# A change to a kernel

A Trainium2 kernel in raw Bass. Each change is traced through the code before it is run; then its result is given, and at the end why.

## The inputs

From the reference program:

~~~python
D_MODEL = 1024
BATCH = 1
SEQ = 512
DEPTH = 1
ATTN_HEAD_DIM = 64
ATTN_WIDTH = D_MODEL // 2
ATTN_HEADS = ATTN_WIDTH // ATTN_HEAD_DIM
GLA_HEADS = 4
GLA_VAL_WIDTH = D_MODEL // 2
GLA_KEY_WIDTH = GLA_VAL_WIDTH // 2
GLA_DK = GLA_KEY_WIDTH // GLA_HEADS
GLA_DV = GLA_VAL_WIDTH // GLA_HEADS
GLA_GATE_RANK = 16
GLA_TAU = 16.0
GLA_CHUNK = 64
MIX_WIDTH = ATTN_WIDTH + GLA_VAL_WIDTH
IN_SPLITS = (ATTN_WIDTH, ATTN_WIDTH, ATTN_WIDTH,
             GLA_KEY_WIDTH, GLA_KEY_WIDTH, GLA_VAL_WIDTH, GLA_VAL_WIDTH, 2 * GLA_GATE_RANK)
IN_WIDTH = sum(IN_SPLITS)
DILATED_BRANCHES = ((128, 1), (512, 4), (2048, 16))
HALF_SPAN = 64
T5_BUCKETS = 32
T5_MAX_DISTANCE = 1024
NEG_INF = -1e30
N_EXPERTS = 32
TOP_K = 4
D_FF = D_MODEL
SWIGLU_LIMIT = 7.0
SWIGLU_ALPHA = 1.702
MOE_BLOCK = 128
NORM_EPS = 1e-5
kernel_name = "hybrid_dilated_attn_gla_moe_encoder"
_drawn_inputs = setup_inputs
def setup_inputs(seed: int = 0) -> dict:
    key = jax.random.key(seed)
    ks = jax.random.split(key, 20)
    f32 = jnp.float32
    nrm = lambda k, shape, s: jax.random.normal(k, shape, f32) * s
    return {
        "x": nrm(ks[0], (BATCH, SEQ, D_MODEL), 1.0),
        "norm1_g": 1.0 + nrm(ks[1], (DEPTH, D_MODEL), 0.02),
        "w_in": nrm(ks[2], (DEPTH, D_MODEL, IN_WIDTH), D_MODEL ** -0.5),
        "rel_bias": nrm(ks[3], (T5_BUCKETS, ATTN_HEADS), 0.5),
        "gla_wg_fwd": nrm(ks[4], (DEPTH, GLA_GATE_RANK, GLA_KEY_WIDTH), GLA_GATE_RANK ** -0.5),
        "gla_bg_fwd": nrm(ks[5], (DEPTH, GLA_KEY_WIDTH), 0.1),
        "gla_wg_bwd": nrm(ks[6], (DEPTH, GLA_GATE_RANK, GLA_KEY_WIDTH), GLA_GATE_RANK ** -0.5),
        "gla_bg_bwd": nrm(ks[7], (DEPTH, GLA_KEY_WIDTH), 0.1),
        "gla_norm_g": 1.0 + nrm(ks[8], (DEPTH, GLA_VAL_WIDTH), 0.02),
        "w_out": nrm(ks[9], (DEPTH, MIX_WIDTH, D_MODEL), MIX_WIDTH ** -0.5),
        "norm2_g": 1.0 + nrm(ks[10], (DEPTH, D_MODEL), 0.02),
        "router_w": nrm(ks[11], (DEPTH, D_MODEL, N_EXPERTS), D_MODEL ** -0.5),
        "router_b": nrm(ks[12], (DEPTH, N_EXPERTS), 0.01),
        "moe_w1": nrm(ks[13], (DEPTH, N_EXPERTS, D_MODEL, 2 * D_FF), D_MODEL ** -0.5),
        "moe_b1": nrm(ks[14], (DEPTH, N_EXPERTS, 2 * D_FF), 0.01),
        "moe_w2": nrm(ks[15], (DEPTH, N_EXPERTS, D_FF, D_MODEL), D_FF ** -0.5),
        "moe_b2": nrm(ks[16], (DEPTH, N_EXPERTS, D_MODEL), 0.01),
        "final_g": 1.0 + nrm(ks[17], (D_MODEL,), 0.02),
    }
def setup_inputs(seed=0):
    import zlib
    import numpy as np
    out = dict(_drawn_inputs(seed))
    spreads = {}
    factors = {'moe_b1': 8.0, 'moe_b2': 8.0, 'final_g': 2.874}
    for name, (base, spread) in spreads.items():
        noise = np.random.default_rng([zlib.crc32(name.encode()), seed]).standard_normal(out[name].shape)
        drawn = base * np.exp(spread * noise) if base else spread * noise
        out[name] = __import__('jax').numpy.asarray(drawn.astype(out[name].dtype))
    for name, factor in factors.items():
        out[name] = (out[name] * factor).astype(out[name].dtype)
    return out
~~~

## The kernel

This version passes the check below. Parts that the changes do not touch are left out, as marked.

~~~python
from contextlib import ExitStack
import numpy as np
import concourse.bass as bass
from concourse import mybir
F32 = mybir.dt.float32
I32 = mybir.dt.int32
U32 = mybir.dt.uint32
ALU = mybir.AluOpType
ACT = mybir.ActivationFunctionType
AX = mybir.AxisListType
P = 128
D, SEQ = 1024, 512
NT, NK = SEQ // P, D // P
# ... lines 14 to 22 left out
E, TOPK, FF = 32, 4, 1024
NF = FF // P
LIMIT, ALPHA = 7.0, 1.702
SLOTS = 96
GR = 32
NG = SLOTS // GR
NJ = P // GR
THR = (SEQ - 1) // SLOTS
MAXO = SEQ * TOPK // (SLOTS + 1)
HALF = (MAXO + 1) // 2
OV_COLS = E * THR
COLS = E + OV_COLS + 1
PAD = 4096
NEG = -1e30
REL = 1024
TW = SEQ + 3 * P
CI, CU, CO, CIO = 0, 128, 256, 384
CTH = CIO + SLOTS
CTK = CTH + THR
CJ = CTK + NT
NCF = CJ + 1
V1, V2, VB, VG, NV = 0, 8, 16, 20, 24
def shape_constants():
# ... lines 46 to 50 left out
    cf[:, CIO:CTH] = np.arange(SLOTS)
    cf[:, CTH:CTK] = SLOTS * np.arange(1, THR + 1)
    cf[:, CTK:CJ] = NJ * (P * np.arange(NT)[None, :] + p[:, None] - PAD)
    cf[:, CJ] = NJ * PAD + p // GR
# ... lines 55 to 71 left out
    oh[33, 0:SEQ] = NJ * (np.arange(SEQ) - PAD)
# ... lines 73 to 75 left out
def pre_jobs():
# ... lines 77 to 93 left out
    for t in range(NT):
        jobs += [(("at", t, par), "v") for par in range(2)] + [(("go", t), "v")]
# ... lines 96 to 113 left out
    late += [(("xT", NT - 1, 1), "v"), (("lg", NT - 1), "v"), (("rank", NT - 1), "v"), (("total",), "v")]
# ... lines 115 to 117 left out
    jobs += [(("tab",), "v", 7)] + [(name, "v", (ring + n) % 7) for n, name in enumerate((("x0", 0), ("x0", 1), ("rep",)))]
    return jobs
def encoder_block(nc, x, norm1_g, norm2_g, bg_f, bg_b, gla_g, w_in, rel_bias, wg_f, wg_b, w_out, router_w, router_b,
                  w1, b1, w2, b2, final_g, const_f, const_late, const_i, const_rel, out):
    ctx = ExitStack()
    def sem(name):
        return ctx.enter_context(nc.semaphore(name))
    SIZE = 53208
    RING = 40960
    mem = ctx.enter_context(nc.sbuf_tensor("mem", [P, SIZE], F32))
    def view(at, *shape, parts=P, dt=F32):
        n = int(np.prod(shape))
        assert at + n <= SIZE
        a = mem[0:parts, at:at + n]
        if dt is not F32:
            a = a.bitcast(dt)
        if len(shape) == 2:
            a = a.rearrange("p (a b) -> p a b", a=shape[0])
        if len(shape) == 3:
            a = a.rearrange("p (a b c) -> p a b c", a=shape[0], b=shape[1])
        if len(shape) == 4:
            a = a.rearrange("p (a b c d) -> p a b c d", a=shape[0], b=shape[1], c=shape[2])
        return a
# ... lines 141 to 151 left out
    QD, KD, KS = view(o_qd, 4, 512), view(o_kd, 4, 512), view(o_ks, 4, 512)
    RELF, OH = view(o_kd, REL, parts=HA), view(o_kd + REL, REL, parts=33)
    VRW, RX = view(o_ks, P, parts=NV), view(o_ks + P, HA, parts=33)
    GQ, GK = view(o_gqk, 2, SEQ), view(o_gqk + 1024, 2, SEQ)
    KN = view(o_gqk, 4, NT, P)
    GO = view(o_gqk, NT, 512)
    MIX = view(o_ks, 2, NT, NK // 2, P)
    gA, gB = view(o_ga, 4, 512), view(o_gb, 4, 512)
    ST = view(o_ga, 4, NCH, DV)
    GV = view(o_gv, NT, 512)
    gT_, AB = view(o_gt, 4, 512), view(o_gt, 4, 512)
    WO = view(32768, NK, D)
    LP = [view((wC, wD, wA, wC)[h // 2] + 2048 * (h % 2), NT, SEQ) for h in range(HA)]
    PT = [view((wA, wC, wD, wA)[h // 2] + 2048 * (h % 2), NT, SEQ) for h in range(HA)]
    at = o_qd
    def take(n):
        nonlocal at
        at += n
# ... lines 170 to 176 stand in the diff
    LG = view(take(E), E)
    OHV = view(take(TOPK * E), TOPK, E)
    MSEL = view(take(NT * E), NT, E)
    MSUM = [view(take(E), E) for _ in range(2)]
    JUNK2 = view(take(512), 512)
    FST, RK = view(take(TOPK), TOPK), view(take(1), 1)
    assert at <= o_ks, at
    X = view(RING, NT, D)
    o_l = RING
    HB = view(o_l, NG, 2 * FF // NJ)
    SGM = view(o_l + 1536, NG, FF // NJ)
    ACTV = view(o_l + 2304, NG, FF // NJ)
    YB = view(o_l + 2304, NG, D // NJ)
    ATT = view(o_l + 3072, NG, NF, GR)
    o_t = RING + 4096
    TB = view(o_t, 4, TW)
    JUNK = view(o_t, D)
    HN = [view(o_t + D * q, D) for q in range(2)]
    HT = [view(o_t + 2048 + NK * P * q, NK, P) for q in range(2)]
    XG = view(o_t, NG, D // NJ)
# ... lines 197 to 202 stand in the diff
    CMP = view(take(E * THR), E, THR)
    NB, BE = view(take(E), E), view(take(E), E)
    PAIR = view(take(HALF), HALF, parts=GR)
    BLK = view(take(2), 2, parts=GR)
    PN, PN2, PNE, PNL, FULL, FULL2, FIRST, SHIFT = (view(take(1), 1, parts=GR) for _ in range(8))
# ... lines 208 to 215 stand in the diff
    assert at <= o_t + 4 * TW + 2048, at
    at = o_t + 4 * TW + 2048
    o_av = o_t + 4 * TW
    AV = view(o_av, NT, 512)
    MSK = view(o_av, 2, 512)
    o_wg, o_zt, o_gz = take(512), take(512), take(256)
    WGt, ZT = view(o_wg, 2, 256), view(o_zt, SEQ)
    win["gz"] = view(o_gz, NK, 32)
    SQT = view(o_zt, SEQ)
    G2Q = view(o_zt, D // NJ)
    B1Q, B1T = view(o_wg, 2 * FF // NJ), view(o_zt, 2 * FF // NJ)
    B2Q, B2T = view(o_gz, D // NJ), view(o_t + 1536, D // NJ)
    CF = view(take(NCF), NCF)
    o_ci = take(2 * P)
    CIt = view(o_ci, 2 * P, dt=I32)
    VT = view(take(NV), NV)
    EG = view(take(32), 4, NCH)
    ssq = view(take(NT * 2), NT, 2)
# ... lines 234 to 248 left out
    assert at <= SIZE, at
    at = o_ci
# ... lines 251 to 255 left out
    EMAP = view(take(64), 64, parts=1, dt=I32)
    CMAP = view(take(64), 64, parts=1, dt=I32)
    PAIRS = view(take(3), 3, parts=1, dt=I32)
    assert at <= o_ci + 2 * P, at
# ... lines 260 to 263 left out
    ident = CF[:, CI:CI + P]
    ones = CF[:, CO:CO + P]
    above = CF[:, CU:CU + P]
    thr = CF[:, CTH:CTH + THR].unsqueeze(1)
# ... lines 268 to 273 left out
    tab_d = nc.dram_tensor("tab_d", [SLOTS * OV_COLS, 2], I32)
    jobs = pre_jobs()
    index = {name: j for j, (name, _, _) in enumerate(jobs)}
    emptied, before = [], []
# ... lines 278 to 283 left out
    bank_full = sem("bank_full")
    bank_empty = {"v": sem("bank_empty_v"), "a": sem("bank_empty_a")}
    def bank_of(name):
        return bank[jobs[index[name]][2]]
    def wait_empty(eng, *names):
        most = {}
        for n in names:
            j = index[n]
            most[jobs[j][1]] = max(most.get(jobs[j][1], 0), emptied[j])
        for e, v in most.items():
            eng.wait_ge(bank_empty[e], v)
    def wait_full(eng, name):
        eng.wait_ge(bank_full, index[name] + 1)
    s_ident, s_const, s_vec, s_oh, s_rel, s_wg = (sem(n) for n in (
        "ident_loaded", "const_loaded", "vec_loaded", "onehot_loaded", "relbias_loaded", "gatew_loaded"))
    s_x = [sem(f"x{t}_loaded") for t in range(NT)]
    s_win = {k: sem(f"win_{k}_loaded") for k in ("gqk", "gz", "gv", "go", "aq", "ak", "av")}
    s_relst, s_wo, s_rw = sem("rel_stored"), sem("wout_loaded"), sem("router_loaded")
    s_tb = [sem(f"toeplitz{i}_loaded") for i in range(4)]
    s_ms = sem("pool_memset")
    ch_v, ch_a = sem("vector_chain"), sem("scalar_chain")
    s_var, s_sq, s_sd = sem("variance_ready"), sem("squares_summed"), sem("root_taken")
    s_xn = sem("x_normalized")
    s_ln, s_b, s_gd, s_ex, s_k = (sem(n) for n in (
        "gate_log_ready", "decay_sum_ready", "decay_rest_ready", "decay_exp_ready", "decayed_ready"))
    s_sig0 = sem("out_gate_sigmoid")
    s_zero = sem("score_buffer_zero")
    s_os = sem("gla_out_ready")
    s_neg, s_p, s_rd, s_pn = (sem(n) for n in (
        "row_max_ready", "probs_ready", "denominators_inverted", "probs_normalized"))
    s_rs = sem("inverse_root_ready")
    s_rwg = sem("router_scaled")
    s_hx, s_hn, s_hst = sem("x_by_norm2_ready"), sem("h_ready"), [sem(f"h{t}_stored") for t in range(NT)]
    s_dt, s_exg, s_exr = sem("choices_ready"), sem("top_logits_ready"), sem("top_exp_ready")
    s_rhs, s_tabm = sem("table_operands_ready"), sem("table_tile_added")
    s_tabr, s_acc0 = sem("table_ready"), sem("residual_stored")
    s_emap, s_cmap, s_pay = sem("block_count_ready"), sem("block_maps_ready"), sem("overflow_entries_ready")
    s_tz, s_ov, s_ovl = sem("overflow_table_zero"), sem("overflow_stored"), sem("overflow_loaded")
    s_w1 = [[sem(f"w1_{'ab'[q]}{k}_loaded") for k in range(NK // 2)] for q in range(2)]
    s_w2 = [sem(f"w2_half{f}_loaded") for f in range(2)]
    s_used = sem("weight_slot_used")
    s_idx, s_gath, s_yst = sem("indices_copied"), sem("tokens_gathered"), sem("y_added")
    s_xt = sem("xt_ready")
    s_oh0, s_g2q = sem("first_onehot_ready"), sem("norm2_quarters_loaded")
    s_b1, s_b1p = sem("b1_loaded"), sem("b1_spread")
    s_hf, s_sig, s_act = sem("hidden_full"), sem("sigmoid_ready"), sem("act_ready")
    s_gi, s_gc, s_si = sem("glu_input_ready"), sem("gates_copied"), sem("rows_ready")
    s_at, s_yf, s_yn = sem("act_t_ready"), sem("y_full"), sem("y_ready")
    s_b2, s_b2p, s_yb = sem("b2_loaded"), sem("b2_spread"), sem("y_with_b2_ready")
    s_yl = [sem(f"sum{t}_loaded") for t in range(NT)]
    s_fin, s_out, s_fg, s_sum = sem("final_ready"), sem("out_stored"), sem("final_g_loaded"), sem("final_root_inverted")
    s_row, s_vl, s_ohl = sem("token_row_loaded"), sem("last_tokens_copied"), sem("last_onehot_ready")
    s_add, s_tot = sem("last_block_turned"), sem("total_ready")
    USES = NK // 2 + 2
    LATE = 3
    LAST = ((2, 3, 4, 5), (6, 7, 0, 1), (6, 7, 0, 1), (2, 3, 4, 5))
# ... lines 340 to 346 stand in the diff
        for t in range(NT):
            sp.dma_start(X[:, t, :], x[t * P:(t + 1) * P, :]).then_inc(s_x[t], 16)
        wv = w_in.rearrange("(k p) n -> p k n", p=P)
        def load_win(name, off, w=512):
            sp.dma_start(win[name], wv[:, :, off:off + w]).then_inc(s_win[name], 16)
        load_win("gqk", OFF_GQK)
        sp.dma_start(OH, const_rel[0:33, :]).then_inc(s_oh, 16)
        load_win("gz", OFF_GZ, 32)
        load_win("aq", OFF_AQ)
        sp.dma_start(CF[:, P:NCF], const_f[:, P:NCF]).then_inc(s_const, 16)
        sp.dma_start(CIt, const_i).then_inc(s_const, 16)
        load_win("ak", OFF_AK)
        load_win("gv", OFF_GV)
        wait_full(sp, ("gqk", 3))
        load_win("av", OFF_AV)
        wait_full(sp, ("aq", 3))
        load_win("go", OFF_GO)
# ... lines 364 to 370 stand in the diff
            sp.dma_start(W1[q][:, 2 * k:2 * k + 2, :],
                         w1[e].rearrange("(p k) n -> p k n", k=NK)[:, 2 * k:2 * k + 2, :]).then_inc(s_w1[q][k], 16)
        def static_w2(f, e):
            sp.dma_start(W2[:, 4 * f:4 * f + 4, :],
                         w2[e].rearrange("(p f) n -> p f n", f=NF)[:, 4 * f:4 * f + 4, :]).then_inc(s_w2[f], 16)
        wait_full(sp, ("pv", NP - 1))
        for k in range(NK // 2):
            static_w1(0, k, 0)
        static_w1(1, 0, 1)
        wait_full(sp, ("gT", HG - 1))
        static_w1(1, 1, 1)
        for j in range(NJ):
            sp.dma_start(G2Q[GR * j:GR * (j + 1), :], bass.AP(norm2_g.tensor, j * (D // NJ), [[0, GR], [1, D // NJ]])).then_inc(s_g2q, 16)
        sp.wait_ge(s_tz, 16)
        sp.dma_start(B1Q[::GR, :], b1[0, :].rearrange("(j n) -> j n", j=NJ)).then_inc(s_b1, 16)
        sp.dma_start(B2Q[::GR, :], b2[0, :].rearrange("(j n) -> j n", j=NJ)).then_inc(s_b2, 16)
        rows = sum_d.ap().rearrange("(t p j) n -> t p (j n)", p=P, j=NJ)
        for t in range(NT):
            wait_full(sp, ("wo", t, 1))
            quarter = slice(512 * t, 512 * (t + 1))
            sp.dma_start(W1[1][:, NK - 2:NK, quarter],
                         w1[1].rearrange("(p k) n -> p k n", k=NK)[:, NK - 2:NK, quarter]).then_inc(s_w1[1][NK // 2 - 1], 16)
            if t == NT - 1:
                static_w2(0, 0)
            sp.wait_ge(s_hn, t + 1)
# ... lines 396 to 407 stand in the diff
                         w1[bass.ds(e, 1), :, :].rearrange("e (p k) n -> (e p) k n", k=NK)[:, 2 * k:2 * k + 2, :]
                         ).then_inc(s_w1[q][k], 16)
        def load_w2(f, e):
            sp.dma_start(W2[:, 4 * f:4 * f + 4, :],
                         w2[bass.ds(e, 1), :, :].rearrange("e (p f) n -> (e p) f n", f=NF)[:, 4 * f:4 * f + 4, :]
                         ).then_inc(s_w2[f], 16)
        def reload(i, q, place):
            e1 = sp.value_load(EMAP[0:1, bass.ds(2 * i + (q + 1), 1)], min_val=0, max_val=E - 1)
            e2 = sp.value_load(EMAP[0:1, bass.ds(2 * i + (q + 2), 1)], min_val=0, max_val=E - 1)
            for k in range(NK // 2 + 1):
                if k == place:
                    for f in range(2):
                        sp.wait_ge(s_used, 2 * USES * i + (USES * q + NK // 2 + f + 1))
                        load_w2(f, e1)
                if k < NK // 2:
                    if k < place:
                        sp.wait_ge(s_used, 2 * USES * i + (USES * q + k + 1))
                    load_w1(q, k, e2)
        early = loaded(sp, N_EARLY)
# ... lines 427 to 432 stand in the diff
        sp.wait_ge(s_used, 2 * USES * pairs + NK // 2)
        sp.dma_start(ROW, bass.AP(const_rel.tensor, 33 * REL, [[0, P], [1, SEQ]])).then_inc(s_row, 16)
        sp.dma_start(FG, bass.AP(final_g.tensor, 0, [[0, P], [1, D]])).then_inc(s_fg, 16)
        e1 = sp.value_load(EMAP[0:1, bass.ds(2 * pairs + 1, 1)], min_val=0, max_val=E - 1)
        for f in range(2):
            sp.wait_ge(s_used, 2 * USES * pairs + (NK // 2 + f + 1))
            load_w2(f, e1)
        sp.wait_ge(s_yst, 96 * pairs + 48)
        for t in range(NT):
            sp.dma_start(XF[:, t, :], rows[t]).then_inc(s_yl[t], 16)
        for t in range(NT):
            sp.wait_ge(s_fin, t + 1)
            sp.dma_start(out[t * P:(t + 1) * P, :], XF[:, t, :]).then_inc(s_out, 16)
        sp.wait_ge(s_out, 16 * NT)
    @block.tensor
    def _(pe):
        done = [0]
        def begin(name):
# ... lines 451 to 453 left out
            return bank_of(name)
# ... lines 455 to 569 left out
        def chunk_scores(t):
            if t == 0:
                pe.wait_ge(s_k, 12)
            for par in range(2):
                b = begin(("at", t, par))
# ... lines 575 to 581 left out
                full(("at", t, par), m)
        def gla_out(t):
            wait_empty(pe, ("at", t, 0), ("at", t, 1), *[("ds", i, par) for i in range(4) for par in range(2)])
            for par in range(2):
                b = begin(("o", t, par))
                r = slice(DK * par, DK * par + DK)
                for fc in range(2):
# ... lines 589 to 594 left out
                    parts = [(d, half) for d in range(2) for half in range(2)
                             if (d, 2 * t + half) not in ((0, 0), (1, NCH - 1))]
                    for q, (d, half) in enumerate(parts):
                        i, n = 2 * d + fc, 2 * t + half
                        m = pe.matmul(b[CH * half:CH * half + CH, col], QD[r, i, n * CH:(n + 1) * CH],
                                      ST[r, i, n, :], start=False, stop=q == len(parts) - 1, skip_group_check=True)
# ... lines 601 to 644 left out
        def first_tokens(t, r):
# ... lines 646 to 648 left out
            for j in range(NJ):
                m = pe.matmul(bank_of(("x0", r // 2))[GR * j:GR * (j + 1), (r % 2) * 256:(r % 2) * 256 + 256],
# ... lines 651 to 653 left out
        tab = bank_of(("tab",))
        def table(t):
            if t == 0:
                begin(("tab",))
            pe.wait_ge(s_rhs, t + 1)
            for a in range(TOPK):
                m = pe.matmul(tab[0:SLOTS, 0:2 * E], ONS[t % 2][:, a, :], RHS[t % 2][:, a, :, :],
# ... lines 661 to 698 left out
        turned_x(u, 1)
        wait_empty(pe, ("xT", u, 1))
        full(("lg", u), logits(b, u, range(4, NK)))
        for r in range(NG):
            first_tokens(0, r)
        first_tokens(1, 0)
        ranks(u)
        b = begin(("total",))
        pe.matmul(b[:, 0:E], ones, MSUM[u - 2], start=True, stop=False)
        full(("total",), pe.matmul(b[:, 0:E], ones, MSEL[:, u, :], start=False, stop=True))
        first_tokens(1, 1)
        first_tokens(1, 2)
        first_tokens(2, 0)
        first_tokens(2, 1)
        full(("tab",), table(u))
        first_tokens(2, 2)
        first_tokens(u, 0)
        for r in range(1, NG):
            full(("x0", r // 2), first_tokens(u, r))
# ... lines 718 to 724 stand in the diff
            for j in range(NJ):
                m = pe.matmul(bank[r][GR * j:GR * (j + 1), :], XT[:, r, k, :],
                              W1[q][:, k, 512 * j:512 * (j + 1)], start=k == 0, stop=k == NK - 1)
            return m
        def product(r, f2):
            for c in range(2):
                for j in range(NJ):
                    m = pe.matmul(bank[3 + r][GR * j:GR * (j + 1), 0:256],
                                  ATT[:, r, 2 * f2 + c, :], W2[:, 2 * f2 + c, 256 * j:256 * (j + 1)],
                                  start=f2 == 0 and c == 0, stop=f2 == NF // 2 - 1 and c == 1,
                                  skip_group_check=True)
            return m
        def also():
            return pe.matmul(bank[7][:, 0:4], ident, ident[:, 0:4], start=True, stop=True, skip_group_check=True)
        def expert(i, q, groups):
            pe.wait_ge(s_xt, 2 * NG * i + (NG * q + NG))
            for k in range(NK - LATE):
                if k % 2 == 0:
# ... lines 743 to 750 left out
                    m = hidden(q, r, k)
                    if r == groups - 1 and k % 2 and (groups == NG or k < NK - 1):
                        m.then_inc(s_used, 1)
                if r < NG - 1:
                    m.then_inc(s_hf, 1)
            if groups < NG:
                also().then_inc(s_used, 1)
            for r, f in (((0, 0), (1, 0), (0, 1), (2, 0), (1, 1), (2, 1)) if groups == NG else
                         ((0, 0), (1, 0), (0, 1), (1, 1))):
                if f == 0:
                    pe.wait_ge(s_at, 2 * NG * i + (NG * q + r + 1))
                if r == 0:
                    pe.wait_ge(s_w2[f], 32 * i + (16 * q + 16))
                product(r, 2 * f)
                m = product(r, 2 * f + 1)
                if f == 1 and r < NG - 1:
                    m.then_inc(s_yf, 1)
                elif r == groups - 1:
                    m.then_inc(s_used, 1)
# ... lines 770 to 776 stand in the diff
        with pe.Fori(0, full_pairs) as i:
            expert(i, 0, NG)
            expert(i, 1, NG)
        with pe.Fori(full_pairs, pairs + 1) as i:
            expert(i, 0, NG)
            expert(i, 1, NG - 1)
        pe.wait_ge(s_yl[0], 16)
        for j in range(NJ):
            if j:
                pe.wait_ge(s_yb, 2 * NG * pairs + (NG + j))
            pe.matmul(bank[LAST[0][j]][:, 0:D // NJ], ident, XF[:, 0, j * (D // NJ):(j + 1) * (D // NJ)],
                      start=True, stop=False, skip_group_check=True)
        pe.wait_ge(s_ohl, NG - 1)
        for t in range(NT):
            if t == 2:
                pe.wait_ge(s_tot, 1)
            if t == 3:
                pe.wait_ge(s_fin, 1)
            for r in range(NG - 1):
# ... lines 796 to 803 left out
    def _(pool):
# ... lines 805 to 826 left out
        pool.dma_start(tab_d.ap().rearrange("(s c) v -> s (c v)", s=SLOTS), B1Q[0:SLOTS, 0:2 * OV_COLS].bitcast(I32)).then_inc(s_tz, 16)
        pool.wait_ge(s_tz, 16)
        last_row = pool.to_reg(SEQ * NJ - 1)
        last_entry = pool.to_reg(SLOTS * OV_COLS - 1)
        quarters = hn_d.ap().rearrange("t (j n) -> (t j) n", j=NJ)
        def rows_of(dst, column):
            return pool.tensor_tensor(dst, TABI[:, :, column, 0:1].rearrange("p a b c -> p (a b c)"),
                                      CJI.to_broadcast([P, NG]), ALU.add)
        def gather(column, copied):
            rows_of(GI, column).then_inc(s_idx, 1)
            pool.wait_ge(s_idx, copied)
            hold(NG)
            for r in range(NG):
                pool.indirect_dma_start(out=XG[:, r, :], out_offset=None, in_=quarters,
                                        in_offset=bass.IndirectOffsetOnAxis(GI[:, r:r + 1], 0),
                                        bounds_check=last_row, oob_is_err=False).then_inc(s_gath, 16)
        def normed(t):
            for n in range(2):
                half = slice(n * 512, (n + 1) * 512)
                wait_empty(pool, ("wo", t, n))
                pool.tensor_tensor(HN[t % 2][:, half], X[:, t, half], G2[:, half], ALU.mult).then_inc(s_hx, 1)
        def overflow(t):
            pool.wait_ge(s_pay, t + 1)
            hold(NG + 1 + t)
            for a in range(TOPK):
# ... lines 852 to 858 stand in the diff
        pool.wait_ge(s_hst[0], 16)
        normed(2)
        overflow(1)
        pool.wait_ge(s_hst[1], 16)
        normed(3)
        overflow(2)
        pool.memset(TABI[:, :, COLS - 1, :], 0).then_inc(s_idx, 1)
        pool.wait_ge(s_hst[2], 16)
        pool.wait_ge(s_hst[3], 16)
        pool.wait_ge(s_tabr, 1)
        pool.wait_ge(s_xt, NG)
        gather(slice(1, 2), 2)
        overflow(3)
        pool.wait_ge(s_ov, 16 * NT * TOPK)
        for j in range(NJ):
            pool.dma_start(TABI[GR * j:GR * (j + 1), :, E:COLS - 1, :],
                           tab_d.ap().rearrange("(g i c) v -> i g c v", g=NG, i=GR)).then_inc(s_ovl, 16)
        pool.wait_ge(s_ovl, 16 * NJ)
        pool.wait_ge(s_cmap, 2)
        pool.wait_ge(s_acc0, 16 * NT)
        pool.wait_ge(s_emap, 3)
        pairs = loaded(pool, N_PAIRS)
        with pool.Fori(0, 2 * pairs + 1) as g:
            column = pool.value_load(CMAP[0:1, bass.ds(g, 1)], min_val=0, max_val=COLS - 1)
            pool.tensor_copy(GTC, TAB[:, :, bass.ds(column, 1), 1:2].rearrange("p a b c -> p (a b c)")).then_inc(s_gc, 1)
            rows_of(SI, bass.ds(column, 1)).then_inc(s_si, 1)
            column = pool.value_load(CMAP[0:1, bass.ds(g + 2, 1)], min_val=0, max_val=COLS - 1)
            pool.wait_ge(s_xt, NG * g + 2 * NG)
# ... lines 887 to 895 left out
        column = pool.value_load(CMAP[0:1, bass.ds(2 * pairs + 1, 1)], min_val=0, max_val=COLS - 1)
# ... lines 897 to 903 left out
    def _(act):
        def emptied_by(ins):
            ins.then_inc(bank_empty["a"], 1)
        def plain(name, dst, scale=1.0):
            wait_full(act, name)
            emptied_by(act.activation(dst, bank_of(name)[:, :], ACT.Copy, scale=scale))
        def by_tiles(name, k, scale=1.0):
            wait_full(act, name)
            emptied_by(act.activation(MIX[:, k // 4, :, k % 4, :], bank_of(name)[:, :].rearrange("p (t b) -> p t b", t=NT), ACT.Copy,
# ... lines 913 to 928 left out
        for t in range(1, NT):
            wait_empty(act, ("vec",))
            wait_full(act, ("nT", t, 1))
            for c in range(4):
                k = 4 + c
                ins = act.activation(NTt[:, k, t * P:(t + 1) * P], bank_of(("nT", t, 1))[:, c * P:(c + 1) * P], ACT.Copy,
# ... lines 935 to 940 left out
        emptied_by(act.activation(RELF[:, 512:1024], bank_of(("rel", 1))[0:HA, :], ACT.Copy))
# ... lines 942 to 988 left out
        for i in range(4):
            wait_full(act, ("kst", i))
            emptied_by(act.activation(KN[:, i, :, :], bank_of(("kst", i))[:, :].rearrange("p (a b) -> p a b", b=P), ACT.Copy))
# ... lines 992 to 1009 left out
        for t in range(NT):
            wait_full(act, ("go", t))
            act.activation(GO[:, t, :], bank_of(("go", t))[:, :], ACT.Sigmoid).then_inc(s_sig0, 1)
# ... lines 1013 to 1015 left out
            for par in range(2):
                wait_full(act, ("o", t, par))
                emptied_by(act.activation(OS[t].rearrange("p (f q e) -> p q f e", f=2, q=2)[:, par, :, :],
                                          bank_of(("o", t, par))[:, 0:256].rearrange("p (f e) -> p f e", f=2), ACT.Copy))
# ... lines 1020 to 1033 left out
        def turned_x(t):
            wait_full(act, ("xT", t, 0))
            emptied_by(act.activation(HT[t % 2][:, 0:4, :], bank_of(("xT", t, 0))[:, :].rearrange("p (a b) -> p a b", b=P),
# ... lines 1037 to 1057 left out
        act.wait_ge(s_emap, 3)
        act.wait_ge(s_cmap, 2)
        pairs = loaded(act, N_PAIRS)
        with act.Fori(0, 2 * pairs + 2) as g:
            following = act.value_load(EMAP[0:1, bass.ds(g + 1, 1)], min_val=0, max_val=E - 1)
# ... lines 1063 to 1082 left out
    def _(v):
        chain = [0]
        def link(ins):
            chain[0] += 1
            ins.then_inc(ch_v, 1)
            v.wait_ge(ch_v, chain[0])
# ... lines 1089 to 1098 left out
        def turned_n(t, q):
            wait_full(v, ("nT", t, q))
            emptied_by(v.tensor_tensor(NTt[:, 4 * q:4 * q + 4, t * P:(t + 1) * P],
                                       bank_of(("nT", t, q))[:, :].rearrange("p (a b) -> p a b", b=P),
# ... lines 1103 to 1106 left out
        emptied_by(v.tensor_copy(VT, bank_of(("vec",))[:, 0:NV]))
# ... lines 1108 to 1116 left out
        emptied_by(v.tensor_copy(RELF[:, 0:512], bank_of(("rel", 0))[0:HA, :]))
        wait_full(v, ("gz",))
        emptied_by(v.tensor_copy(ZT, bank_of(("gz",))[:, :]))
        for i in range(4):
            wait_full(v, ("gate", i))
            emptied_by(v.tensor_scalar(gA[:, i, :], bank_of(("gate", i))[:, :], VT[:, VB + i:VB + i + 1], None, ALU.add))
# ... lines 1123 to 1146 left out
        def logits(i, t):
            for h in (2 * i, 2 * i + 1):
# ... lines 1149 to 1151 left out
                emptied_by(v.tensor_tensor_reduce(
                    out=LP[h][:, t, :], in0=bank_of(("s", h, t))[:, :],
# ... lines 1154 to 1165 left out
        def states(i):
# ... lines 1167 to 1171 left out
            for q, n in enumerate(order):
                add = bank_of(("ds", i, n % 2))[:, (n // 2) * DV:(n // 2 + 1) * DV]
# ... lines 1174 to 1184 left out
        def turned(h, *kbs):
            for kb in kbs:
                wait_full(v, ("pt", h, kb))
                emptied_by(v.tensor_copy(PT[h][:, kb, :], bank_of(("pt", h, kb))[:, :]))
# ... lines 1189 to 1210 left out
        def masked(t):
            for par in range(2):
                wait_full(v, ("at", t, par))
                if t >= 2:
                    wait_full(v, ("o", t - 2, 1))
                for fc in range(2):
                    ins = v.copy_predicated(
                        AB[:, 2 * (t % 2) + par, fc * 256:(fc + 1) * 256].rearrange("p (d c) -> p d c", d=2), mask,
                        bank_of(("at", t, par))[:, fc * 256:(fc + 1) * 256].rearrange("p (d c) -> p d c", d=2))
# ... lines 1220 to 1228 left out
        for t in range(NT):
# ... lines 1230 to 1233 left out
            emptied_by(v.tensor_tensor(GO[:, t, :], GO[:, t, :], bank_of(("go", t))[:, :], ALU.mult))
            logits(3, t)
            if t:
                gla_squares(t - 1)
        def gated(t):
            o3 = OS[t].rearrange("p (h e) -> p h e", h=HG)
            link(v.tensor_tensor(o3, o3, bcast(st16[:, t, :], DV), ALU.mult))
            v.tensor_tensor(OS[t], OS[t], GO[:, t, :], ALU.mult).then_inc(s_os, 1)
        normalize(3, NT - 1)
        turned(4, 1, 3)
        gla_squares(NT - 1)
        v.tensor_scalar(st16, st16, 1.0 / DV, EPS, ALU.mult, ALU.add).then_inc(s_var, 1)
        turned(5, 1, 3)
        wait_empty(v, ("go", NT - 1))
        turned(6, 1, 3)
        v.wait_ge(s_sd, NT + 1)
        link(v.reciprocal(st16, st16))
        gated(0)
        gated(1)
# ... lines 1253 to 1264 stand in the diff
            wait_full(v, ("wo", t, n))
            emptied_by(v.tensor_tensor(X[:, t, n * 512:(n + 1) * 512], bank_of(("wo", t, n))[:, :],
                                       X[:, t, n * 512:(n + 1) * 512], ALU.add))
        def variance(t):
            v.wait_ge(s_sq, NT + 2 * t + 2)
            v.tensor_scalar(st4[:, t:t + 1], ssq[:, t, 0:1], ssq[:, t, 1:2], 1.0 / D, ALU.add, ALU.mult).then_inc(s_var, 1)
        def inverse(t):
            v.wait_ge(s_sd, NT + 2 + t)
            v.reciprocal(st4[:, t:t + 1], st4[:, t:t + 1]).then_inc(s_rs, 1)
        def turned_x(t):
            wait_full(v, ("xT", t, 1))
            emptied_by(v.tensor_copy(HT[t % 2][:, 4:8, :], bank_of(("xT", t, 1))[:, :].rearrange("p (a b) -> p a b", b=P)))
        def top4(t):
            wait_full(v, ("lg", t))
            v.wait_ge(s_rs, t + 1)
            emptied_by(v.scalar_tensor_tensor(LG, bank_of(("lg", t))[:, 0:E], st4[:, t:t + 1], RB,
                                              ALU.mult, ALU.add))
            wait_empty(v, ("lg", t))
# ... lines 1283 to 1291 left out
            v.tensor_scalar(RHS[t % 2][:, :, :, 0], OHT[t % 2], CF[:, CTK + t:CTK + t + 1], None, ALU.mult)
        def slotted(t):
            wait_full(v, ("rank", t))
            emptied_by(v.tensor_tensor(OHV, OHT[t % 2],
                                       bank_of(("rank", t))[:, 0:E].unsqueeze(1).to_broadcast([P, TOPK, E]), ALU.mult))
# ... lines 1297 to 1300 left out
            v.tensor_scalar(OH0[t], CF[:, CIO + 1:CIO + 1 + SLOTS], RK, st4[:, t:t + 1],
                            ALU.is_equal, ALU.mult).then_inc(s_oh0, 1)
            link(v.tensor_tensor(ONS[t % 2], bcast(RA[:, TOPK * t:TOPK * (t + 1)], SLOTS), slots, ALU.is_equal))
# ... lines 1304 to 1307 left out
        def overflowing(t):
# ... lines 1309 to 1311 left out
            v.tensor_copy(PAYI[:, t, :, 0], CF[:, CTK + t:CTK + t + 1].to_broadcast([P, TOPK])).then_inc(ch_v, 1)
            v.tensor_copy(PAY[:, t, :, 1], GT[:, t, :]).then_inc(ch_v, 1)
# ... lines 1314 to 1316 left out
            link(v.scalar_tensor_tensor(SA, rank, float(OV_COLS), IXF[:, t, :], ALU.mult, ALU.add))
            link(v.scalar_tensor_tensor(SA, OV, float(E - SLOTS * OV_COLS), SA, ALU.mult, ALU.add))
            link(v.tensor_scalar(NO, OV, 0.0, 1.0e6, ALU.is_equal, ALU.mult))
            v.scalar_tensor_tensor(DST[:, TOPK * t:TOPK * (t + 1)], SA, -float(E), NO, ALU.add, ALU.add).then_inc(s_pay, 1)
        for t in range(NT):
            if t:
                turned_x(t - 1)
                top4(t - 1)
            added(t, 0)
            if t:
                slotted(t - 1)
                overflowing(t - 1)
            added(t, 1)
            variance(t)
            if t < NT - 1:
                inverse(t)
        u = NT - 1
        turned_x(u)
        inverse(u)
# ... lines 1336 to 1342 stand in the diff
            for r in range(NG):
                v.transpose(XT[:, r, :, :], XG[:, r, :].rearrange("p (i k) -> p k i", k=NK)).then_inc(s_xt, 1)
        def linked(*some):
            for ins in some:
                ins.then_inc(ch_v, 1)
            chain[0] += len(some)
# ... lines 1349 to 1355 stand in the diff
               v.tensor_tensor_scan(NTH, ones[0:GR, 0:n_rest], MANY, 0.0, ALU.mult, ALU.add))
        some = NTH[:, n_rest - 1:n_rest]
        linked(v.tensor_tensor_scan(BE, ones[:, 0:E], NB, 0.0, ALU.mult, ALU.add),
# ... lines 1359 to 1369 stand in the diff
        v.tensor_scalar(PAIRS[:, N_EARLY:N_EARLY + 1], FULL[0:1, :], float(rest), PNL[0:1, 0:1],
                        ALU.is_equal, ALU.add).then_inc(s_emap, 1)
        v.tensor_scalar(PAIRS[:, N_PAIRS:N_PAIRS + 1], FULL[0:1, :], float(rest), PNE[0:1, 0:1],
                        ALU.is_equal, ALU.add).then_inc(s_emap, 1)
        v.wait_ge(s_g2q, 16 * NJ)
        v.wait_ge(s_hst[NT - 2], 16)
        v.wait_ge(s_hst[NT - 1], 16)
        wait_full(v, ("x0", 0))
        emptied_by(v.tensor_tensor(XG[:, 0:2, :], bank_of(("x0", 0))[:, :].rearrange("p (r n) -> p r n", r=2),
                                   G2Q.unsqueeze(1).to_broadcast([P, 2, D // NJ]), ALU.mult))
        wait_full(v, ("x0", 1))
        emptied_by(v.tensor_tensor(XG[:, 2, :], bank_of(("x0", 1))[:, 0:D // NJ], G2Q, ALU.mult))
        wait_empty(v, ("x0", 1))
        tokens_turned()
        wait_full(v, ("rep",))
        rows = bank_of(("rep",))[:, 0:NG * 2 * E].rearrange("p (g e v) -> p g e v", g=NG, v=2)
        v.tensor_copy(TABI[:, :, 0:E, 0], rows[:, :, :, 0]).then_inc(s_tabr, 1)
        emptied_by(v.tensor_copy(TAB[:, :, 0:E, 1], rows[:, :, :, 1]))
        overflowing(u)
        linked(v.tensor_scalar(FULL2, FULL, 2.0, None, ALU.mult),
               v.tensor_scalar(FIRST, FULL, float(rest), None, ALU.add),
               v.tensor_scalar(SHIFT, FULL, 2.0, float(1 - 2 * rest), ALU.mult, ALU.add),
               v.scalar_tensor_tensor(DIF, NTH, -1.0, FEW, ALU.add, ALU.subtract),
               v.tensor_tensor(OVE, wide(BE[0:GR, :], E), BLK.unsqueeze(2).to_broadcast([GR, 2, E]), ALU.is_le))
        linked(v.tensor_tensor(DIF, DIF, MANY, ALU.mult),
               v.tensor_reduce(OF, OVE, AX.X, ALU.add))
        linked(v.tensor_scalar(PN2, PN, 2.0, None, ALU.mult),
               v.tensor_tensor(ORD, DIF, FEW, ALU.add),
               v.tensor_tensor(OVE, OVE, wide(NB[0:GR, :], E), ALU.mult))
        linked(v.tensor_scalar(REST, BLK, PN2, None, ALU.subtract),
               v.tensor_scalar(USED, BLK, PN2, None, ALU.is_lt),
               v.tensor_scalar(DIF, ORD, FULL2, 0.0, ALU.subtract, ALU.max),
               v.tensor_scalar(FEW, ORD, FIRST, SHIFT, ALU.is_ge, ALU.mult),
               v.tensor_reduce(OM, OVE, AX.X, ALU.add))
        linked(v.tensor_tensor(ORD, ORD, DIF, ALU.add), v.tensor_tensor(OM, BLK, OM, ALU.subtract),
               v.tensor_scalar(OU, OF, float(E), 1.0e4, ALU.is_ge, ALU.mult))
        linked(v.tensor_tensor(ORD, ORD, FEW, ALU.add),
               v.scalar_tensor_tensor(OM, OM, float(E), OF, ALU.mult, ALU.add),
               v.tensor_scalar(OF, OF, float(E - 1), None, ALU.min))
# ... lines 1409 to 1415 stand in the diff
               v.tensor_scalar(OM, OM, float(COLS - 1), None, ALU.add))
        linked(v.tensor_tensor(OM, OM, UNKNOWN, ALU.mult),
               v.tensor_tensor(COLS_IN[:, 0:2, 0], REST, OF, ALU.add))
# ... lines 1419 to 1426 stand in the diff
        next_b1()
        v.wait_ge(s_b2, 16)
        v.stream_shuffle(B2T, B2Q, [0] * GR).then_inc(s_b2p, 1)
        v.wait_ge(s_acc0, 16 * NT)
        v.wait_ge(s_cmap, 2)
        pairs = loaded(v, N_PAIRS)
        before_loop = chain[0]
        with v.Fori(0, 2 * pairs + 2) as g:
            steps = [0]
            def step(ins):
                steps[0] += 1
                ins.then_inc(ch_v, 1)
                v.wait_ge(ch_v, STEPS * g + before_loop + steps[0])
            v.wait_ge(s_b1p, g + 1)
            def clamp(r):
                if r < NG - 1:
                    v.wait_ge(s_hf, 2 * g + r + 1)
                else:
# ... lines 1445 to 1487 left out
        def total(t):
# ... lines 1489 to 1499 left out
        total(1)
        final_norm(0)
        total(2)
        total(3)
# ... lines 1504 to 1506 left out
def kernel(**inputs):
# ... lines 1508 to 1511 left out
    arrays = {
# ... lines 1513 to 1519 left out
        "final_g": a["final_g"].reshape(1, D), "const_f": cf, "const_late": cl, "const_i": ci, "const_rel": oh,
# ... lines 1521 to 1528 left out
~~~

## The check

Each version is built for the chip and then run in the instruction-level simulator with its race detector on. The run must end, and the outputs must be finite and agree with the reference within bounds. A version can fail by a data race, a semaphore race, a deadlock, NaN or inf, wrong values, a read of memory that it has not written, or a refusal by the build. The simulator fills memory that was never written with NaN and refuses most reads of bytes that still belong to an earlier tile. The race detector takes semaphore waits and drains, with what follows from them, as order. Queue order serves between TensorE's matmuls and transposes, except in the row-tile case below; on another engine it does not order a compute instruction's write after an earlier compute instruction's read, whatever the distance. It also counts as data races, when nothing orders them, two engines on one PSUM bank and 32-partition quadrant, reads included; two matmuls from different row tiles of one tiling mode into one bank and quadrant; and two Pool instructions in which different Q7 cores both read or both write the same 16 partitions, the cores being counted from each operand's start partition. A wait on an engine's compute instruction covers its earlier compute instructions. Most reads of SBUF or PSUM bytes last written under another tensor's name are refused, padding included.

## Change 1, to the kernel above

~~~diff
--- before.py
+++ after.py
@@ -170,7 +170,6 @@
         return at - n
     RWs = view(take(NK * E), NK, E)
     G2 = view(take(D), D)
-    SEL = view(take(NG * P), NG, P)
     RHS = [view(take(2 * TOPK * E), TOPK, E, 2) for _ in range(2)]
     ONS = [view(take(TOPK * SLOTS), TOPK, SLOTS) for _ in range(2)]
     OHT = [view(take(TOPK * E), TOPK, E) for _ in range(2)]
@@ -197,6 +196,7 @@
     XT = view(o_t + 768, NG, NK, GR)
     at = o_t + 4096
     OH0 = [view(at + 2 * COLS * (t % NG) + 2 * E + SLOTS * (t // NG), SLOTS) for t in range(NT)]
+    SEL = [view(at + 2 * COLS * g + 2 * E + 2 * SLOTS, P) for g in range(NG)]
     TAB = view(at, NG, COLS, 2)
     TABI = view(take(2 * NG * COLS), NG, COLS, 2, dt=I32)
     T96 = view(take(2 * E), 2 * E, parts=SLOTS)
@@ -208,8 +208,8 @@
     REST, OF, OM, OU, UNKNOWN, USED = (view(take(2), 2, parts=GR) for _ in range(6))
     YN = view(o_t + 2048, NG, D // NJ)
     z = o_t + 2816
-    MANY, NTH, FEW, DIF, ORD = (view(z + E * n, E - 2, parts=GR) for n in range(5))
-    WHO = view(z + 160, 2, E - 2, parts=GR)
+    MANY, NTH, FEW, DIF, ORD = (view(z + E * n, E - 4, parts=GR) for n in range(5))
+    WHO = view(z + 160, 2, E - 4, parts=GR)
     OVE = view(z + 224, 2, E, parts=GR)
     COLS_IN, ROWS_OUT = view(z + 288, 4, GR, parts=GR), view(z + 416, 4, GR, parts=GR)
     assert z + 544 <= o_t + 4 * TW
@@ -340,7 +340,7 @@
     STEPS = 9
     N_FULL, N_PAIRS, N_EARLY = 0, 1, 2
     def loaded(engine, n):
-        return engine.value_load(PAIRS[0:1, n:n + 1], min_val=(1, E // 2 - 1, E // 2 - 3)[n], max_val=E // 2 + HALF)
+        return engine.value_load(PAIRS[0:1, n:n + 1], min_val=(2, E // 2 - 1, E // 2 - 3)[n], max_val=E // 2 + HALF)
     block = ctx.enter_context(nc.Block())
     @block.sync
     def _(sp):
@@ -364,7 +364,8 @@
         wait_full(sp, ("o", NT - 1, 1))
         sp.dma_start(RWs, router_w.rearrange("(k p) e -> p k e", p=P)).then_inc(s_rw, 16)
         sp.dma_start(G2, bass.AP(norm2_g.tensor, 0, [[0, P], [1, D]])).then_inc(s_rw, 16)
-        sp.dma_start(SEL.rearrange("p a b -> p (a b)"), const_late).then_inc(s_rw, 16)
+        for g in range(NG):
+            sp.dma_start(SEL[g], const_late[:, g * P:(g + 1) * P]).then_inc(s_rw, 16)
         sp.dma_start(RB, bass.AP(router_b.tensor, 0, [[0, P], [1, E]])).then_inc(s_rw, 16)
         sp.dma_start(WO, w_out.rearrange("(k p) n -> p k n", p=P)).then_inc(s_wo, 16)
         def static_w1(q, k, e):
@@ -396,12 +397,9 @@
             sp.dma_start(hn_d[t * P:(t + 1) * P, :], HN[t % 2]).then_inc(s_hst[t], 16)
             sp.dma_start(rows[t], X[:, t, :]).then_inc(s_acc0, 16)
         static_w2(1, 0)
-        sp.wait_ge(s_xt, NG)
-        wait_empty(sp, ("rep",))
-        sp.wait_ge(s_pay, NT)
+        wait_full(sp, ("tab",))
         static_w1(1, 2, 1)
         sp.wait_ge(s_emap, 3)
-        sp.wait_ge(s_cmap, 2)
         pairs = loaded(sp, N_PAIRS)
         def load_w1(q, k, e):
             sp.dma_start(W1[q][:, 2 * k:2 * k + 2, :],
@@ -427,6 +425,7 @@
         with sp.Fori(0, early) as i:
             for q in range(2):
                 reload(i, q, NK // 2)
+            sp.wait_ge(s_cmap, 2)
         for n in range(2):
             for q in range(2):
                 reload(early + n, q, NK // 2 - 1 - 2 * n - q)
@@ -718,7 +717,7 @@
         b = begin(("rep",))
         wait_empty(pe, ("tab",))
         for g in range(NG):
-            m = pe.matmul(b[:, g * 2 * E:(g + 1) * 2 * E], SEL[0:SLOTS, g, :], T96, start=True, stop=True)
+            m = pe.matmul(b[:, g * 2 * E:(g + 1) * 2 * E], SEL[g][0:SLOTS, :], T96, start=True, stop=True)
         full(("rep",), m)
         assert done[0] == len(jobs)
         def hidden(q, r, k):
@@ -770,7 +769,6 @@
             if groups < NG:
                 also().then_inc(s_used, 1)
                 pe.wait_ge(s_at, 2 * NG * i + (NG * q + NG))
-        wait_empty(pe, ("rep",))
         pe.wait_ge(s_emap, 3)
         full_pairs = loaded(pe, N_FULL)
         pairs = loaded(pe, N_PAIRS)
@@ -852,7 +850,7 @@
                 pool.indirect_dma_start(out=tab_d.ap(), out_offset=bass.IndirectOffsetOnAxis(DST[:, TOPK * t + a:TOPK * t + a + 1], 0),
                                         in_=PAYI[:, t, a, :], in_offset=None, bounds_check=last_entry,
                                         oob_is_err=False).then_inc(s_ov, 16)
-        pool.wait_ge(s_rw, 64)
+        pool.wait_ge(s_rw, 96)
         normed(0)
         normed(1)
         overflow(0)
@@ -1253,12 +1251,12 @@
         turned(7, 1, 3)
         gated(2)
         gated(3)
-        v.wait_ge(s_rw, 64)
+        v.wait_ge(s_rw, 96)
         v.tensor_tensor(RWs, RWs, bcast(VT[:, V2:V2 + NK], E), ALU.mult).then_inc(s_rwg, 1)
         io = CF[:, CIO:CIO + E]
         slots = CF[:, CIO:CIO + SLOTS].unsqueeze(1).to_broadcast([P, TOPK, SLOTS])
-        v.tensor_copy(EMAP[:, 0:2], CF[0:1, CIO:CIO + 2]).then_inc(ch_v, 1)
-        v.tensor_copy(CMAP[:, 0:2], CF[0:1, CIO:CIO + 2]).then_inc(ch_v, 1)
+        v.tensor_copy(EMAP[:, 0:4], CF[0:1, CIO:CIO + 4]).then_inc(ch_v, 1)
+        v.tensor_copy(CMAP[:, 0:4], CF[0:1, CIO:CIO + 4]).then_inc(ch_v, 1)
         v.tensor_copy(CJI, CF[:, CJ:CJ + 1]).then_inc(ch_v, 1)
         chain[0] += 3
         def added(t, n):
@@ -1336,7 +1334,7 @@
         top4(u)
         slotted(u)
         wait_full(v, ("total",))
-        v.tensor_scalar(MANY, bank_of(("total",))[0:GR, 2:E], float(2 * GR), None, ALU.is_gt).then_inc(ch_v, 1)
+        v.tensor_scalar(MANY, bank_of(("total",))[0:GR, 4:E], float(2 * GR), None, ALU.is_gt).then_inc(ch_v, 1)
         chain[0] += 1
         emptied_by(v.tensor_tensor(CMP, bcast(bank_of(("total",))[:, 0:E], THR), thr.to_broadcast([P, E, THR]), ALU.is_gt))
         def tokens_turned():
@@ -1349,7 +1347,7 @@
             v.wait_ge(ch_v, chain[0])
         def wide(a, n):
             return a.unsqueeze(1).to_broadcast([GR, 2, n])
-        n_rest = E - 2
+        n_rest = E - 4
         rest = n_rest // 2
         wait_empty(v, ("total",))
         linked(v.tensor_reduce(NB, CMP, AX.X, ALU.add),
@@ -1359,11 +1357,11 @@
                v.tensor_scalar(FULL, some, float(-rest), 0.0, ALU.add, ALU.max))
         linked(v.tensor_scalar(PAIR, CF[0:GR, CIO:CIO + HALF], 2.0, BE[0:GR, E - 1:E], ALU.mult, ALU.is_lt))
         linked(v.tensor_reduce(PN, PAIR, AX.X, ALU.add))
-        v.tensor_scalar(PAIRS[:, N_FULL:N_FULL + 1], FULL[0:1, :], PN[0:1, 0:1], 1.0, ALU.add, ALU.add).then_inc(s_emap, 1)
+        v.tensor_scalar(PAIRS[:, N_FULL:N_FULL + 1], FULL[0:1, :], PN[0:1, 0:1], 2.0, ALU.add, ALU.add).then_inc(s_emap, 1)
         wait_full(v, ("tab",))
         emptied_by(v.tensor_copy(T96, bank_of(("tab",))[0:SLOTS, 0:2 * E]))
-        linked(v.tensor_scalar(BLK[:, 0:1], CF[0:GR, CTK:CTK + 1], 1.0 / NJ, float(PAD - 2), ALU.mult, ALU.add),
-               v.tensor_scalar(BLK[:, 1:2], CF[0:GR, CTK:CTK + 1], 1.0 / NJ, float(PAD - 2 + GR), ALU.mult, ALU.add),
+        linked(v.tensor_scalar(BLK[:, 0:1], CF[0:GR, CTK:CTK + 1], 1.0 / NJ, float(PAD - 4), ALU.mult, ALU.add),
+               v.tensor_scalar(BLK[:, 1:2], CF[0:GR, CTK:CTK + 1], 1.0 / NJ, float(PAD - 4 + GR), ALU.mult, ALU.add),
                v.tensor_scalar(PNE, PN, float(E // 2 - 1), None, ALU.add),
                v.tensor_scalar(PNL, PN, float(E // 2 - 3), None, ALU.add),
                v.scalar_tensor_tensor(FEW, CF[0:GR, CIO:CIO + n_rest], some, NTH, ALU.add, ALU.subtract))
@@ -1409,7 +1407,7 @@
         linked(v.tensor_tensor(WHO, wide(ORD, n_rest), REST.unsqueeze(2).to_broadcast([GR, 2, n_rest]), ALU.is_equal),
                v.scalar_tensor_tensor(OM, OM, float(E), OU, ALU.add, ALU.add),
                v.tensor_tensor(OF, OF, USED, ALU.mult))
-        linked(v.tensor_tensor(WHO, WHO, wide(CF[0:GR, CIO + 2:CIO + E], n_rest), ALU.mult),
+        linked(v.tensor_tensor(WHO, WHO, wide(CF[0:GR, CIO + 4:CIO + E], n_rest), ALU.mult),
                v.tensor_scalar(OM, OM, float(COLS - 1), float(1 - COLS), ALU.min, ALU.add))
         linked(v.tensor_reduce(REST, WHO, AX.X, ALU.add), v.tensor_tensor(OM, OM, USED, ALU.mult))
         linked(v.tensor_scalar(UNKNOWN, REST, 0.0, None, ALU.is_equal),
@@ -1419,8 +1417,8 @@
         linked(v.tensor_tensor(COLS_IN[:, 2:4, 0], REST, OM, ALU.add))
         linked(v.transpose(ROWS_OUT.rearrange("p a b -> p (a b)"), COLS_IN.rearrange("p a b -> p (a b)")))
         lines = ROWS_OUT[0:1, :, :].rearrange("p (m a) b -> p m (a b)", m=2)
-        v.tensor_copy(EMAP[:, 2:64], lines[:, 0, 2:64]).then_inc(s_cmap, 1)
-        v.tensor_copy(CMAP[:, 2:64], lines[:, 1, 2:64]).then_inc(s_cmap, 1)
+        v.tensor_copy(EMAP[:, 4:64], lines[:, 0, 4:64]).then_inc(s_cmap, 1)
+        v.tensor_copy(CMAP[:, 4:64], lines[:, 1, 4:64]).then_inc(s_cmap, 1)
         def next_b1():
             v.stream_shuffle(B1T, B1Q, [0] * GR).then_inc(s_b1p, 1)
         v.wait_ge(s_b1, 16)
~~~

### Trace

1. The diff, hunk by hunk.
   - `SEL` leaves the `o_qd` arena; `RHS`, `ONS`, `OHT` and later views slide down 384 words.
   - `SEL` becomes three `[P, 128]` views inside the `TAB` area at `o_t + 4096`.
   - `MANY`..`ORD` and `WHO` go from 30 to 28 columns.
   - `loaded`: `N_FULL` minimum goes from 1 to 2.
   - SP loads `SEL` with three DMAs on `s_rw`.
   - SP drops waits on `s_xt`, `rep` emptied and `s_pay` before `static_w1(1, 2, 1)` for `wait_full(sp, ("tab",))`, and moves its `s_cmap` wait into the `Fori`.
   - PE reads `SEL[g][0:SLOTS, :]` and drops `wait_empty(pe, ("rep",))`.
   - Pool and Vector wait for 96 on `s_rw`.
   - `EMAP` and `CMAP` are preset for four entries; the sort covers 28 experts, with its constants changed from 2 to 4.

2. Geometry of the new `SEL`. `THR` = 511 // 96 = 5, `OV_COLS` = 160, `COLS` = 193, so one `TAB` group spans 386 words. `OH0[t]` takes 64..159 for t = 0..2, and 160..255 of group 0 for t = 3. `SEL[g]` takes 256..383. Column 192, which Pool zeroes, is words 384 and 385. Do they collide? No: 64 + 192 + 128 = 384.

3. Does a later write hit `SEL` before PE reads it? Pool's load of `TABI[..., E:COLS - 1, :]` covers words 64..383. It follows `pool.wait_ge(s_tabr, 1)`, which Vector raises after `wait_full(v, ("rep",))`, so the `rep` matmuls are over. This direction closes.

4. What held the bytes before? `TW` = 512 + 384 = 896, so `o_av = o_t + 4 * TW` = `o_t + 3584`, and `AV = view(o_av, NT, 512)` spans `o_t + 3584`..`o_t + 5632`. `SEL[0]` starts at `o_t + 4352`, which is `AV` word 768: `AV[:, 1, 256:384]`. `SEL[1]` is words 1154..1281: `AV[:, 2, 130:258]`. `SEL[2]` is words 1540..1667: `AV[:, 3, 4:132]`. At 64 columns per head, the first is exactly heads 4 and 5 of key block 1. The new load therefore overwrites attention values.

5. When is the load issued? SP executes `wait_full(sp, ("o", NT - 1, 1))`, then issues `RWs`, `G2` and the three `SEL` DMAs with no other wait. `wait_full(sp, ("pv", NP - 1))` comes only after these and `WO`. The `o` wait protected the old place, `o_qd`, whose last reader is `gla_out`; it must now protect `AV`.

6. Can the product for heads 4 and 5 be finished by `("o", 3, 1)`? It needs `PT[5]`, whose blocks 1 and 3 are written by `turned(5, 1, 3)`. Vector's order is `normalize(3, NT - 1)`, `turned(4, 1, 3)`, `gla_squares(NT - 1)`, the `st16` scale, then `turned(5, 1, 3)`. `gla_squares(3)` squares `OS[3]`, which ScalarE fills from `bank_of(("o", t, par))` after `wait_full(act, ("o", t, par))`. Its body is left out, but the squares of tile 3 cannot exist before `("o", 3, 1)` is full. So `turned(5, 1, 3)`, and hence the product reading `AV` for head 5, comes after `("o", 3, 1)`.

7. That makes a write after read with no edge. The `SEL[0]` DMA starts once `("o", 3, 1)` is full. The `pv` matmul reading `AV[:, 1, 256:384]` runs after a later Vector copy and signals SP only through `("pv", ...)`, which SP awaits later. The Trainium skill's DMA page says ordering comes from semaphores and that DMA engines do not themselves wait on them; SP has made no wait here that covers the read. The body of the `pv` matmuls is left out, but `AV` is the token-by-512 value tile and these products are its natural reader. If the DMA lands first, the values of heads 4 and 5 are also wrong.

8. Semaphore count on `s_rw`. `RWs`, `G2`, three `SEL` and `RB` give six DMAs, 6 × 16 = 96. Pool and Vector both wait for 96, the total, so no partial sum can satisfy them.

9. Block maps. SP's `reload(0, 0)` reads `EMAP` entries 1 and 2, and `reload(0, 1)` reads 2 and 3, all preset. The preset precedes the Vector instructions raising `s_emap` to 3, which SP awaits. Trip 1 reads 3..5, after the `s_cmap` wait at the end of trip 0. `early` is at least 13, so trip 0 always runs. Pool, ScalarE and Vector still wait for `s_cmap` 2 before their loops. Does the preset meet the later write of `4:64`? The ranges are disjoint.

10. Sort constants. `n_rest` = 28 and `rest` = 14; `MANY` reads `4:E`, 28 columns, matching its view. `BLK` becomes position minus 4, and `N_FULL` gains 2 for two fixed pairs. `WHO` needs 56 words in the 64 from `z + 160` to `z + 224`. These agree.

11. PE without `wait_empty(pe, ("rep",))`. `expert(0, 0, NG)` waits for `s_xt` 3, raised by `tokens_turned()` before Vector copies `rep`. Hidden matmuls write `bank[0]`..`bank[2]`; `rep` sits in `(ring + 2) % 7`, and `ring` is computed in left-out lines. Products to banks 3 to 5 wait for `s_at`, raised inside the loops and later than that copy. Whether the first group collides cannot be settled.

12. SP's weaker wait before `static_w1(1, 2, 1)`. `("tab",)` full closes the reads of `RHS` and `ONS`; `overflowing(u)` still runs afterwards, and its scratch and the address of `W1[1]` stand in left-out lines. This stays open, secondary to step 7.

13. Weighing. The map, counter and sort changes hold. Steps 11 and 12 are possible faults resting on unseen addresses. Step 7 holds on every schedule, since the head-5 product must follow the event that releases the `SEL` load, and no wait orders that load after the product. It is also met earliest, before the output projection. The forecast is a data race on SBUF between the `SEL` DMA and the attention-value matmuls.

Verdict before the run: it fails with a data race (chance of passing: 9 in 100).

### Result

The version failed with a data race.

~~~text
RaceCondition: Single-core race (core 0)
READ(mem) without proper synchronization with prior op WRITE(mem) that updates router_loaded to 48, but this READ only waited on router_loaded >= 0. The prior op is SDMA packets on HWDGE queue of SP (qSPDynamicHW) engines 0,1,2,3,4,5,6,7,8,9,10,11,12,13,14,15 (#16 on engine 0).
Prior Instruction I-71 :  SP DMACopy out=[dt.float32@mem_set+49408:[[53208, 128], [1, 128]]] in=[dt.float32@in_const_late_set:[[384, 128], [1, 128]]] queue=qSPDynamicHW mode=Copy oob_is_err=True cce_op=AluOpType.bypass single_packet=False ant_dge_precooked=True  update:S[router_loaded]+=16
Current Instruction I-1409 :  PE Matmult out=[dt.float32@banks_set+1024:[[4096, 64], [1, 512]]] in=[dt.float32@mem_set+12800:[[53208, 128], [1, 512]], dt.float32@mem_set+49408:[[53208, 128], [1, 64]]] start_tensor_calc=False stop_tensor_calc=False tile_size=(128, 64) tile_position=(0, 0) 
~~~

## Trying a fix

Step 7 found this. 49408 is `o_t + 4352`, so I-71 loads `SEL[0]`, bringing `router_loaded` to 48; I-1409 reads its first 64 columns as head 4's `AV`. All three `SEL` loads must wait for `("pv", NP - 1)`, a wait SP already executes slightly later.

~~~diff
--- before.py
+++ after.py
@@ -365,6 +365,4 @@
         sp.dma_start(RWs, router_w.rearrange("(k p) e -> p k e", p=P)).then_inc(s_rw, 16)
         sp.dma_start(G2, bass.AP(norm2_g.tensor, 0, [[0, P], [1, D]])).then_inc(s_rw, 16)
-        for g in range(NG):
-            sp.dma_start(SEL[g], const_late[:, g * P:(g + 1) * P]).then_inc(s_rw, 16)
         sp.dma_start(RB, bass.AP(router_b.tensor, 0, [[0, P], [1, E]])).then_inc(s_rw, 16)
         sp.dma_start(WO, w_out.rearrange("(k p) n -> p k n", p=P)).then_inc(s_wo, 16)
@@ -376,4 +374,6 @@
                          w2[e].rearrange("(p f) n -> p f n", f=NF)[:, 4 * f:4 * f + 4, :]).then_inc(s_w2[f], 16)
         wait_full(sp, ("pv", NP - 1))
+        for g in range(NG):
+            sp.dma_start(SEL[g], const_late[:, g * P:(g + 1) * P]).then_inc(s_rw, 16)
         for k in range(NK // 2):
             static_w1(0, k, 0)
~~~

The wait on the last `pv` job covers the earlier attention-value matmuls, so none of the three loads can meet their reads. The total on `s_rw` stays 96. Vector waits for it only after `turned(7, 1, 3)` and `gated(3)`, so a cycle with the last product is unlikely. The bank of `rep` and the scratch of `overflowing(u)` rest on left-out lines; a fault hidden there is the main risk. Chance of passing: 77 in 100.

The patched version passed the check.

The pass confirms that ordering the three `SEL` loads behind the attention-value matmuls cures the fault; the version was not run on a chip. "All three `SEL` loads must wait for `("pv", NP - 1)`" asks too much: their words end at head 5, so an earlier `pv` job likely suffices. Given up is overlap: Vector's and Pool's waits for 96, and so Vector's scaling of `RWs`, now also follow the last `pv` job.

## Why change 1 failed

The check's rule decides: semaphore waits and drains, with what follows from them, count as order, and none joined the `SEL` load to the `AV` read. Before the change `SEL` lay in the `o_qd` arena, clear of `AV`.

A chip could be harmed (not run): if the DMA lands first, it replaces attention values still to be read, and the Trainium skill's DMA page puts any semaphore wait on the issuing sequencer before dispatch, where SP made none that covers this read.

The trace in hindsight. The forecast was right. Steps 4, 5 and 7 decided it, and they hold. Step 6 argues its order for head 5, through `turned(5, 1, 3)`; the pair reported is head 4, whose `turned(4, 1, 3)` stands before `gla_squares(NT - 1)`, and the same overlap covers both. Step 6 leaned on the left-out body of `gla_squares`, step 7 on that of the `pv` matmuls; the message confirms that read. The patched version leaves the lines doubted in steps 11 and 12 unchanged and passes, which settles both doubts for the simulator.

To carry over. When a buffer is moved into other scratch, list every earlier tenant of the new words and check that semaphores order the load after the last access to those words; a wait chosen for the old address need not cover the new one.
